# A change to a kernel

A Trainium2 kernel in raw Bass. Each change is traced through the code before it is run; then its result is given, and at the end why.

## The inputs

From the reference program:

~~~python
D_MODEL = 1024
BATCH = 1
SEQ = 256
DEPTH = 1
CHUNK = 64
D_RNN = 1024
RNN_BLOCKS = 16
RNN_BLOCK_DIM = D_RNN // RNN_BLOCKS
CONV_WIDTH = 4
LRU_C = 8.0
N_HEADS = 16
N_KV_HEADS = 4
HEAD_DIM = 64
D_ATTN = N_HEADS * HEAD_DIM
D_KV = N_KV_HEADS * HEAD_DIM
IDX_HEADS = 8
IDX_DIM = 64
TOPK_MAX = 256
D_FF = 4 * D_MODEL
N_BRANCHES = 2
EPS = 1e-6
SPLITS = (D_RNN, D_RNN, D_ATTN, D_KV, D_KV, IDX_HEADS * IDX_DIM, IDX_DIM, IDX_HEADS, N_BRANCHES * D_MODEL)
D_IN = D_RNN + D_RNN + D_ATTN + D_KV + D_KV + IDX_HEADS * IDX_DIM + IDX_DIM + IDX_HEADS + N_BRANCHES * D_MODEL
ATTN_HEADS = 4
QK_DIM = 64
V_DIM = 2 * QK_DIM
ATTN_WIDTH = ATTN_HEADS * V_DIM
ROPE_DIM = QK_DIM // 4
ROPE_THETA = 500000.0
Q_BLOCK = 128
HYENA_WIDTH = D_MODEL // 2
HYENA_ORDER = 2
FILTER_BANDS = 16
FILTER_EMB = 2 * FILTER_BANDS + 1
FILTER_HIDDEN = 64
DECAY_TARGET = 1e-2
FAST_DECAY_PCT = 0.3
SLOW_DECAY_PCT = 1.5
Q_COLS = ATTN_HEADS * 2 * QK_DIM
K_COLS = ATTN_HEADS * 2 * QK_DIM
def setup_inputs(seed=0):
    out = dict(first_inputs(seed))
    for name, value in second_inputs(seed + 1).items():
        if name != "x":
            out[name + "_2"] = value
    return out
def setup_inputs(seed=0):
    import zlib
    import numpy as np
    out = dict(_drawn_inputs(seed))
    spreads = {}
    factors = {'norm1_w': 2.788,
     'rg_ba': 8.0,
     'rg_bx': 8.0,
     'q_norm_w': 8.0,
     'k_norm_w': 8.0,
     'idx_k_norm_w': 3.891,
     'gate_b': 8.0,
     'norm2_w': 2.713,
     'norm1_g_2': 6.416,
     'short_conv_b_2': 8.0,
     'q_norm_g_2': 35.842,
     'k_norm_g_2': 42.098,
     'lambda_q1_2': 64.0,
     'lambda_k1_2': 32.542,
     'lambda_q2_2': 6.429,
     'lambda_k2_2': 200.0,
     'subln_g_2': 58.568,
     'filt_w1_2': 3.664,
     'filt_b1_2': 8.0,
     'filt_w2_2': 3.409,
     'filt_b2_2': 8.0,
     'filt_w3_2': 3.402,
     'filt_b3_2': 8.0,
     'filt_w_out_2': 3.257,
     'filt_freq_2': 8.0,
     'norm2_g_2': 23.841}
    for name, (base, spread) in spreads.items():
        noise = np.random.default_rng([zlib.crc32(name.encode()), seed]).standard_normal(out[name].shape)
        drawn = base * np.exp(spread * noise) if base else spread * noise
        out[name] = __import__('jax').numpy.asarray(drawn.astype(out[name].dtype))
    for name, factor in factors.items():
        out[name] = (out[name] * factor).astype(out[name].dtype)
    return out
~~~

## The kernel

This version passes the check below. Parts that the changes do not touch are left out, as marked.

~~~python
import math
from contextlib import ExitStack
import numpy as np
import concourse.bass as bass
from concourse import mybir
F32 = mybir.dt.float32
F32R = mybir.dt.float32r
ALU = mybir.AluOpType
ACT = mybir.ActivationFunctionType
AX = mybir.AxisListType
P = 128
T = 256
TT = T // P
D = 1024
KD = D // P
KV_HEADS, DH = 4, 64
TOP_K = 64
IDX_HEADS = 8
EPS = 1e-6
SC1 = DH ** -0.5
# ... lines 21 to 47 left out
def constants():
# ... lines 49 to 87 left out
    parts = [("ident", np.eye(P)), ("mean_d", np.full((P, P), 1 / D)), ("mean_64", half),
# ... lines 89 to 97 left out
def two_layers(nc, I, table, cols, out):
    with ExitStack() as ctx:
        sems = {}
        def S(name):
            if name not in sems:
                sems[name] = ctx.enter_context(nc.semaphore(name.replace(" ", "_")))
            return sems[name]
# ... lines 105 to 113 left out
        xT, hT = xh[:, 0:KD, :], xh[:, KD:2 * KD, :]
        with nc.sbuf_tensor("parts", [P, 8192], F32R) as parts:
            pass
        parts_room = sb("parts_room", [P, 8192])
        h_part = [parts[:, i * KD * T:(i + 1) * KD * T].rearrange("p (k t) -> p k t", k=KD) for i in range(2)]
        w_part = [parts[:, 4096 + i * 2048:6144 + i * 2048].rearrange("p (b k c) -> p b k c", b=PIECES, k=PIECE)
                  for i in range(2)]
        sqr = sb("sqr", [P, 2, 512])
        roots_room = sb("roots_room", [P, 1024])
        root, rstd = roots_room[:, 0:512], roots_room[:, 512:1024]
        hid3 = sb("hid3", [64, T])
        small = sb("small", [P, 256])
# ... lines 126 to 132 left out
        bank = [ctx.enter_context(nc.psum_tensor(f"bank{b}", [P, 512], F32)) for b in range(8)]
        emptied = [S(f"bank{b} emptied") for b in range(8)]
# ... lines 135 to 137 left out
        def V(name, k=0):
            return vec[:, VEC[name] + k:VEC[name] + k + 1]
# ... lines 140 to 150 left out
        def pair(v):
            return v.rearrange("p (a b) -> p a b", a=2)
        ident, mean_d, mean_64, mean_128 = C("ident"), C("mean_d"), C("mean_64"), C("mean_128")
# ... lines 154 to 158 left out
        eps = small[:, 0:1]
        mx = small[:, 8:12]
        nmx = small[:, 12:16]
        rsum = small[:, 20:24]
        lru_c = small[:, 24:32]
        lw = [small[:, 32 + 8 * i:40 + 8 * i] for i in range(6)]
        iw = small[:, 80:96]
        lam = small[:, 96:104]
        mx8 = small[:, 104:112]
        slot = small[:, 144:176]
        rowsq = small[:, 192:200]
        rowsum = small[:, 200:202]
        rowroot = small[:, 202:204]
        rowscale = small[:, 204:206]
        expert_norm = small[:, 184:192]
# ... lines 174 to 179 stand in the diff
        vrows = area(2048, 2, P)
        xsquared = area(4128, 2, D)
        xnormed = area(6176, 2, D)
        rnn = area(0, 8, T + 4)
        decay_a = area(0, 8, T)
        xc = area(2080, 8, T)
        ra = area(4128, 8, T)
        ri = area(6176, 8, T)
        gate = area(8224, 8, T)
        qT = area(10272, 8, T)
        yatt = qT
# ... lines 191 to 195 left out
        score = area(16416, 2, T)
        work = area(16928, 2, T)
        iwrows = work[0:IDX_HEADS, 0, :]
# ... lines 199 to 203 left out
        prob = area(21600, 4, T)
# ... lines 205 to 216 left out
        fsq = sqr
# ... lines 218 to 249 left out
        hh = sqr.rearrange("p a b -> p (a b)")
# ... lines 251 to 317 left out
        for name, key in (("qn", "q_norm_w"), ("kn", "k_norm_w"), ("ikn", "idx_k_norm_w"), ("qn2", "q_norm_g_2"),
                          ("kn2", "k_norm_g_2"), ("fb1", "filt_b1_2"), ("fb2", "filt_b2_2"), ("fb3", "filt_b3_2"),
                          ("freq", "filt_freq_2")):
            vec_loads.append((name, I[key]))
        vec_loads.append(("subln", I["subln_g_2"]))
        vec_loads = ([v for v in vec_loads if VEC[v[0]] < ROWS_A], [v for v in vec_loads if VEC[v[0]] >= ROWS_A])
        block = ctx.enter_context(nc.Block())
        use = [0] * 8
        bank_of, dense_at, used_at = {}, {}, {}
# ... lines 327 to 333 stand in the diff
        first_piece = {nh: HALF_PIECES * s for s, nh in enumerate(split_halves)}
        FF_PIECES = HALF_PIECES * len(split_halves)
        FF_IN_PIECES = 8 * UNIT_PIECES
        L2_PIECES = FF_PIECES + 2 * FF_IN_PIECES
        for s, nh in enumerate([(L2 + n, h) for n in range(10) for h in range(2)]):
            first_piece[nh] = L2_PIECES + HALF_PIECES * s
            split_halves.append(nh)
        @block.tensor
        def _(pe):
            def take(b, job):
                if use[b]:
                    pe.wait_ge(emptied[b], use[b])
                use[b] += 1
                bank_of[job] = (b, use[b])
                return bank[b]
            def wait_taken(job):
                b, n = bank_of[job]
                pe.wait_ge(emptied[b], n)
            def mm(o, l, r, first=True, last=True):
                return nc.tensor.matmul(o, lhsT=l, rhs=r, start=first, stop=last)
# ... lines 354 to 358 left out
            def dense_bank(job):
                b = seq["bank"] % 4
                seq["bank"] += 1
                return take(b, job)
            def dense_done(ins, job):
                seq["dense"] += 1
                dense_at[job] = ("dense", seq["dense"])
                used_at[job[0]] = ("dense", seq["dense"])
                ins.then_inc(S("dense"), 1)
            def dense(n, h, src, nk=8):
                if h == 0:
                    slot_ready(n)
                w = slot_view(n, nk)
                ps = dense_bank((n, h))
                for t in range(2):
                    for k in range(nk):
                        c = (2 * h + t) * P
                        last = mm(ps[:, t * T:t * T + T], w[:, k, c:c + P], src[:, k, :], k == 0, k == nk - 1)
                dense_done(last, (n, h))
            def dense_split(n, h, h_set):
                ps = dense_bank((n, h))
                for t in range(2):
                    for q in range(KD // PIECE):
                        p = first_piece[(n, h)] + 2 * t + q
                        pe.wait_ge(S("pieces split"), p + 1)
                        for k in range(PIECE):
                            kk = PIECE * q + k
                            if t == 0:
                                pe.wait_ge(S("h split"), KD * h_set + kk + 1)
                            for m, (a, b) in enumerate(((0, 0), (0, 1), (1, 0))):
                                last = mm(ps[:, t * T:t * T + T], w_part[a][:, p % PIECES, k, :], h_part[b][:, kk, :],
                                          kk == 0 and m == 0, kk == KD - 1 and m == 2)
                        last.then_inc(S("pieces used"), 1)
                dense_at[(n, h)] = ("pieces used", p + 1)
                used_at[n] = ("pieces split", p + 1)
            def token_split(n, h_set, between):
                pss = [dense_bank((n, t)) for t in range(TT)]
                for k in range(KD):
# ... lines 397 to 399 left out
                    for t in range(TT):
                        for m, (a, b) in enumerate(((0, 0), (0, 1), (1, 0))):
                            last = mm(pss[t][:, :], h_part[a][:, k, t * P:t * P + P],
# ... lines 403 to 407 left out
                for t in range(TT):
                    dense_at[(n, t)] = ("pieces used", p + 1)
                used_at[n] = ("pieces split", p + 1)
            def token_major(n, h, t, src, lo, hi):
                w = slot_view(n, 8)
                ps = bank[bank_of[(n, h)][0]]
                o = ps[:, t * T:t * T + hi - lo] if hi - lo == T else ps[:, :]
                for k in range(KD):
                    last = mm(o, src[:, k, t * P:t * P + P], w[:, k, lo:hi], k == 0, k == KD - 1)
                return last
            def norm_stats(n, src, counter, counts):
                ps = take(5, ("stats", n))
                for k in range(KD):
                    pe.wait_ge(S(counter), counts[k])
                    last = mm(ps[:, 0:T], mean_d, src[:, k, :], k == 0, k == KD - 1)
                last.then_inc(S("norm stats"), 1)
            def head_stats(i, n=512):
                ps = take(7, ("heads", i))
                pe.wait_ge(S("head squares"), i + 1)
                mm(ps[:, 0:n], mean_64, sqr[:, i % 2, 0:n]).then_inc(S("head stats"), 1)
            pe.wait_ge(S("identity loaded"), 16)
            pe.wait_ge(S("norm loaded"), 16)
            ps = take(0, "norm")
            nc.tensor.transpose(ps[:, 0:KD], vrows[0:KD, 0, :], ident[0:KD, 0:KD]).then_inc(S("norm turned"), 1)
            for t in range(TT):
                pe.wait_ge(S(f"x {t} loaded"), 16)
            for b in range(4):
                ps = take(4 + b, ("x", b))
                for k in (2 * b, 2 * b + 1):
                    for t in range(TT):
# ... lines 438 to 440 left out
            for b in range(4):
                ps = take(b, ("h", b))
                for t in range(TT):
# ... lines 444 to 449 left out
            def turn_vectors(s, n):
# ... lines 451 to 455 left out
                ps = take(7, ("vec", s))
                nc.tensor.transpose(ps[:, 0:n], vrows[0:n, s, :], ident[0:n, 0:n]).then_inc(S(f"vectors {s} turned"), 1)
            def filter_layer(l):
# ... lines 459 to 464 left out
                ps = take(6, ("filter", l))
                mm(ps[0:64, 0:T], w, src).then_inc(S("filter layer"), 1)
            for b in range(4):
                wait_taken(("h", b))
            dense(0, 0, hT)
# ... lines 470 to 473 left out
            dense_bank((0, 1))
            for t in range(TT):
                last = token_major(0, 1, t, hT, 256, 512)
            dense_done(last, (0, 1))
            pe.wait_ge(S("indexer weights loaded"), 16)
            ps = take(4, "ik")
            for k in range(KD):
                last = mm(ps[0:72, 0:T], ikiw[:, k, :], hT[:, k, :], k == 0, k == KD - 1)
# ... lines 482 to 488 stand in the diff
            pe.wait_ge(S("iw rows"), 1)
            ps = take(5, "iw")
            for t in range(TT):
# ... lines 492 to 499 stand in the diff
                if a == 0:
                    wait_taken("ik")
# ... lines 502 to 523 stand in the diff
                pe.wait_ge(S("keys padded"), 8)
                wait_taken((2 + g // 2, g % 2))
                for i in range(2):
                    ps = take(4 + i, ("att", a, i))
                    mm(ps[:, 0:2 * keys], qT[:, 2 * g + i, q * P:q * P + P], kpad[:, g, :, 0:keys])\
                        .then_inc(S("att scores"), 1)
            def att_turn(a):
                pe.wait_ge(S("probs"), a + 1)
                for kt in range(a % 2 + 1):
                    ps = take(6 + kt, ("turn", a, kt))
                    for j in range(4):
                        last = nc.tensor.transpose(ps[:, j * P:j * P + P], prob[:, j, kt * P:kt * P + P], ident)
                    last.then_inc(S(f"probs turned {kt}"), 1)
            def att_out(a):
# ... lines 538 to 541 left out
                ps = take(7, ("out", a))
                for h in range(2):
                    for kt in range(q + 1):
                        last = mm(ps[64 * h:64 * h + 64, 0:T], vtok[:, kt, g * 64:g * 64 + 64],
# ... lines 546 to 549 left out
            for a in range(8):
                dense_split(*halves.pop(0), 0)
# ... lines 552 to 554 left out
                if a % 2:
                    dense_split(*halves.pop(0), 0)
                att_out(a)
            for k in range(KD):
# ... lines 559 to 561 left out
                ps = take(4 + k % 4, ("rg", k))
                mm(ps[:, 0:T], wa[:, k, :], xc[:, k, :])
                mm(ps[:, T:2 * T], wx[:, k, :], xc[:, k, :]).then_inc(S("rg"), 1)
            for a in range(8):
                wait_taken(("out", a))
            for n in (12, 13):
                for h in range(2):
                    dense(n, h, yatt)
            def filters(o):
                for jt in range(2):
                    for d in range(2):
                        ps = take(4 + 2 * jt + d, ("filter out", o, jt, d))
                        c = o * 1024 + d * 512
                        mm(ps[:, :], hid3[0:64, jt * P:jt * P + P], fwo[0:64, c:c + 512]).then_inc(S("filter out"), 1)
            def spectrum(o):
                pe.wait_ge(S("filter halves"), 2 * (o + 1))
                for m in range(5):
                    ps = take((4, 6, 7)[m % 3], ("spec", o, m))
                    src = fdif if m in (2, 3) else fsum
                    for jt in range(2):
                        if m < 4:
                            last = mm(ps[:, :], fwd[:, jt, m * P:m * P + P], src[:, o, jt, :], jt == 0, jt == 1)
                        else:
                            last = mm(ps[0:1, :], fwd[:, jt, T:T + 1], src[:, o, jt, :], jt == 0, jt == 1)
# ... lines 586 to 589 left out
            dense_split(14, 0, 1)
            dense_split(14, 1, 1)
            filters(1)
            dense_split(15, 0, 1)
            dense_split(15, 1, 1)
            pe.wait_ge(S("late tables loaded"), 16)
            spectrum(0)
            dense_split(16, 0, 2)
            dense_split(16, 1, 2)
            spectrum(1)
            dense_split(17, 0, 2)
            dense_split(17, 1, 2)
# ... lines 602 to 640 left out
            def rope(i):
                wait_taken((L2 + 3 + i // 2, i % 2))
                ps = take(6 if i == 2 else 7, ("rope", i))
                mm(ps[:, :], C("perm"), rot_q[:, i, :] if i < 2 else rot).then_inc(S("rotated"), 1)
            def q_stats(i):
                ps = take(7, ("q stats", i))
                pe.wait_ge(S("head squares"), 7 + i)
# ... lines 648 to 651 left out
                last.then_inc(S("head stats"), 1)
# ... lines 653 to 698 left out
            def att2_scores(a):
                h, q = a // 2, a % 2
                pe.wait_ge(S("heads roped"), 3 + h // 2)
                ps = take(4, ("att2", a))
                mm(ps[:, :], q2[:, h, q * P:q * P + P], kpad2[:, h, :, :]).then_inc(S("att2 scores"), 1)
# ... lines 704 to 717 left out
            def sub_stats(i):
                pe.wait_ge(S("out2 squares"), 2 * i + 2)
                ps = dense_bank(("sub", i))
                mm(ps[:, :], mean_128, sqr[:, i, :]).then_inc(S("sub stats"), 1)
# ... lines 722 to 884 left out
        def _(sp):
# ... lines 886 to 944 left out
            for h in range(2):
                for t in range(TT):
# ... lines 947 to 952 left out
        def _(act):
            A = nc.scalar.activation
            linked = [0]
            def link(ins):
                linked[0] += 1
                ins.then_inc(S("act link"), 1)
                act.wait_ge(S("act link"), linked[0])
            def empty(ins, job):
                ins.then_inc(emptied[bank_of[job][0]], 1)
            def wait_taken(job):
                act.wait_ge(emptied[bank_of[job][0]], bank_of[job][1])
            def ps(job):
                return bank[bank_of[job][0]]
# ... lines 966 to 970 left out
            A(xroot[:, 0:1], eps, ACT.Sqrt).then_inc(S("first root"), 1)
            act.wait_ge(S("x 0 loaded"), 16)
            A(xsquared[:, 0, :], xtok[:, 0, :], ACT.Square, accum_out=xsq[:, 0:1]).then_inc(S("x squares"), 1)
            act.wait_ge(S("x squares"), 1)
            act.wait_ge(S("x squares by vector"), 1)
            A(xroot, xsq, ACT.Sqrt, scale=1.0 / D, bias=eps).then_inc(S("x root"), 1)
            act.wait_ge(S("x scale"), 1)
            A(xnormed[:, 0, :], xtok[:, 0, :], ACT.Copy, scale=xscale[:, 0:1]).then_inc(S("x 0 scaled"), 1)
            wait_taken("norm")
            for b in (0, 2):
                act.wait_ge(S("h turned"), b + 1)
                for i in range(2):
                    k = 2 * b + i
                    ins = A(hT[:, k, :], bank[b][:, i * T:i * T + T], ACT.Copy, scale=V("norm1", k))
                empty(ins, ("h", b))
            for b in (1, 3):
                act.wait_ge(S("x turned"), b + 1)
                empty(A(xT[:, 2 * b:2 * b + 2, :], pair(bank[4 + b][:, :]), ACT.Copy), ("x", b))
            def squares(ahead):
                for k in range(KD):
                    if k == KD - 2:
                        ahead()
                    act.wait_ge(emptied[k % 2], at["ff out"][k % 2] + 1 + k // 2)
                    A(hT[:, k, :], xT[:, k, :], ACT.Square).then_inc(S("squares"), 1)
            roots = [0]
            def root_of(job, n, counter, count, rows_in=P):
                act.wait_ge(S(counter), count)
                if roots[0]:
                    act.wait_ge(S("rstd"), roots[0])
                roots[0] += 1
                empty(A(root[0:rows_in, 0:n], ps(job)[0:rows_in, 0:n], ACT.Sqrt, bias=eps[0:rows_in]), job)
# ... lines 1002 to 1004 left out
            def head_square(i, src, n=512):
                if i >= 2:
                    act.wait_ge(S("head stats"), i - 1)
                A(sqr[:, i % 2, 0:n], src, ACT.Square).then_inc(S("head squares"), 1)
            def half(n, h):
                act.wait_ge(*done((n, h)))
                p = ps((n, h))
                if n == 0 and h == 0:
                    head_square(0, p[:, :])
                elif n == 0:
                    empty(A(vtok, pair(p[:, :]), ACT.Copy), (n, h))
                elif n == 1:
# ... lines 1017 to 1023 stand in the diff
                        act.wait_ge(S("pads set"), 1)
                    empty(A(rnn[:, k:k + 2, 4:T + 4], pair(p[:, :]), ACT.Copy), (n, h))
                elif n in (6, 7):
                    k = 4 * (n - 6) + 2 * h
                    empty(A(gate[:, k:k + 2, :], pair(p[:, :]), ACT.Copy), (n, h))
                elif n in (8, 9, 10, 11):
                    k = 4 * (n - 8) + 2 * h
                    if n == 8 and h == 0:
                        act.wait_ge(S("bias ready"), 2)
                    dst = gates_r[:, k:k + 2, :] if k < 8 else gates_a[:, k - 8:k - 6, :]
                    empty(A(dst, pair(p[:, :]), ACT.Copy), (n, h))
            def round_piece(i, p, first, start):
# ... lines 1036 to 1040 left out
                A(w_part[0][:, p % PIECES], piece_of(n, p), ACT.Copy).then_inc(S("pieces rounded"), 1)
            def round_half(s):
                n, h = split_halves[s]
                for p in range(HALF_PIECES * h, HALF_PIECES * (h + 1)):
                    round_piece(0, p, n, first_piece[(n, 0)])
            def round_next(pieces, first, start):
                for p in range(pieces):
                    round_piece(0, p, first, start)
            def round_h(src, counter, counts):
# ... lines 1050 to 1057 stand in the diff
            act.wait_ge(S("ik"), 1)
# ... lines 1059 to 1072 stand in the diff
                for side in range(2):
                    A(kpad[64 * side:64 * side + 64, g, side, :],
                      knorm[64 * (g % 2):64 * (g % 2) + 64, (g // 2) * T:(g // 2) * T + T], ACT.Copy)\
                        .then_inc(S("keys padded"), 1)
            def index_relu(a):
                act.wait_ge(S("index scores"), a + 1)
                if a >= 2:
# ... lines 1080 to 1110 stand in the diff
                act.wait_ge(S("probs turned 0"), a + 1)
                if a:
                    act.wait_ge(S("att out"), a)
                empty(A(probT[:, 0, :], ps(("turn", a, 0))[:, :], ACT.Copy), ("turn", a, 0))
                if a % 2:
                    if a < 7:
                        round_half(next(ahead))
                    half(*halves.pop(0))
                wait_taken((4 + a // 4, (a // 2) % 2))
                A(xc[:, a, :], rnn[:, a, 1:T + 1], ACT.Identity, scale=V("conv_w", a), bias=V("conv_b", a))\
                    .then_inc(S("first tap"), 1)
            for k in range(KD):
                act.wait_ge(S("rg"), k + 1)
                p = ps(("rg", k))
                A(ra[:, k, :], p[:, 0:T], ACT.Sigmoid, bias=V("ba", k))
                empty(A(ri[:, k, :], p[:, T:2 * T], ACT.Sigmoid, bias=V("bx", k)), ("rg", k))
            act.wait_ge(S("conv"), 8)
            act.wait_ge(S("decay rate"), 2)
            for k in range(KD):
                wait_taken(("rg", k))
                A(decay_a[:, k, :], ra[:, k, :], ACT.Exp, scale=lru_c[:, k:k + 1])
                A(ra[:, k, :], ra[:, k, :], ACT.Tanh, scale=lw[5][:, k:k + 1]).then_inc(S("decays"), 1)
# ... lines 1133 to 1136 left out
            for h in range(2):
                act.wait_ge(S("one less squares"), h + 1)
                A(xc[:, 4 * h:4 * h + 4, :], xc[:, 4 * h:4 * h + 4, :], ACT.Sqrt).then_inc(S("input scale"), 1)
            def take_spectrum(o):
                for m in range(5):
                    act.wait_ge(S("spectrum"), 5 * o + m + 1)
                    if m < 4:
                        ins = A(spec[:, o, m, :], ps(("spec", o, m))[:, :], ACT.Copy)
                    else:
                        wait_taken(("spec", o, 2))
                        ins = A(spec[0:1, o, 2, :], ps(("spec", o, 4))[0:1, :], ACT.Copy)
                    empty(ins, ("spec", o, m))
            for n, gates, c in ((10, gates_a, 8), (8, gates_r, 0)):
                for j in range(4):
                    wait_taken((n + j // 2, j % 2))
                for k in range(KD):
                    ins = A(gates[:, k, :], gates[:, k, :], ACT.Sigmoid, bias=V("gate_b", c + k))
                ins.then_inc(S("first gates opened"), 1)
            round_half(LATE + 0)
            round_h(gate, "y rnn", [1 + k // 4 for k in range(KD)])
            for s in range(1, 5):
                round_half(LATE + s)
            round_h(merged, "merged", [1 + k // 2 for k in range(KD)])
            take_spectrum(0)
            round_half(LATE + 5)
            round_half(LATE + 6)
            take_spectrum(1)
            round_half(LATE + 7)
            def round_x(k):
                wait_taken((16 + k // 4, (k // 2) % 2))
                A(ff_part[0][:, k, :], xT[:, k, :], ACT.Copy, scale=V("norm2", k)).then_inc(S("h rounded"), 1)
# ... lines 1168 to 1174 left out
            A(lam[:, 2:4], lam[:, 0:2], ACT.Exp).then_inc(S("lambda exp"), 1)
            def ff_bank(i, j, to):
# ... lines 1177 to 1181 left out
                A(relu2[:, j % 2, :], bank[j][:, :], ACT.Relu).then_inc(emptied[j], 1)
                act.wait_ge(emptied[j], i + (at["ff in"][j] + 1))
                A(f_part[0][:, bass.ds(i * 8 + 2 * j, 2), :], pair(relu2[:, j % 2, :]), ACT.Square)\
                    .then_inc(S("hidden rounded"), 1)
# ... lines 1186 to 1188 left out
            for h in range(2):
                A(xsq2[:, 4 * h:4 * h + 4, :], xT[:, 4 * h:4 * h + 4, :], ACT.Square).then_inc(S("squares of x"), 1)
# ... lines 1191 to 1214 left out
            def q_roots(i):
                act.wait_ge(S("head stats"), 7 + i)
# ... lines 1217 to 1247 left out
            for a in range(8):
                h, q = a // 2, a % 2
                act.wait_ge(S("maxima2"), a + 1)
                for m in range(2):
                    ins = A(prob2[:, m, :], ps(("att2", a))[:, m * T:m * T + T], ACT.Exp, bias=nmx[:, m:m + 1],
                            scale=q_scale[:, 2 * a + m:2 * a + m + 1], accum_out=rsum[:, m:m + 1])
# ... lines 1254 to 1264 left out
                if q:
                    act.wait_ge(S("att2 out"), h + 1)
                    act.wait_ge(S("head stats"), 10)
                    A(sqr[:, h // 2, (h % 2) * T:(h % 2) * T + T], ps(("out2", h))[:, 0:T], ACT.Square)\
                        .then_inc(S("out2 squares"), 1)
# ... lines 1270 to 1277 left out
            for j in range(4):
# ... lines 1279 to 1282 left out
                ins.then_inc(S("row squares"), 1)
                if j == 0:
                    A(rowroot[:, 0:1], eps, ACT.Sqrt).then_inc(S("root table"), 1)
            act.wait_ge(S("root table"), 1)
            act.wait_ge(S("row sums"), 1)
            A(rowroot, rowsum, ACT.Sqrt, scale=1.0 / D, bias=eps).then_inc(S("row roots"), 1)
            act.wait_ge(S("maxima2"), 9)
            for t in range(TT):
                empty(A(aff[:, t, :], ps(("logits", t))[:, 0:EXPERTS], ACT.Exp, bias=nmx[:, t:t + 1],
                        scale=rowscale[:, t:t + 1], accum_out=rsum[:, t:t + 1]), ("logits", t))
            for j in range(4):
                wait_taken(("x2", j))
            for t in range(TT):
                A(un[:, t, :], x2[:, t, :], ACT.Copy, scale=rowscale[:, t:t + 1]).then_inc(S("un ready"), 1)
# ... lines 1297 to 1301 left out
            with act.Fori(0, GROUPS, 1) as g:
# ... lines 1303 to 1305 left out
                A(spread, bank[4][:, 0:T], ACT.Copy).then_inc(emptied[4], 1)
                act.wait_ge(S("expert block"), g * BLOCKS + GATE_BLOCKS)
                for h in range(2):
                    A(hs[:, 512 * h:512 * h + 512], bank[h][:, :], ACT.Silu).then_inc(emptied[h], 1)
                act.wait_ge(S("hh turned"), g * 2 + 1)
                A(hhT[:, 0:4, :], bank[4][:, :].rearrange("p (k s) -> p k s", k=4), ACT.Copy).then_inc(emptied[4], 1)
                act.wait_ge(S("expert block"), g * BLOCKS + BLOCKS)
                A(eo[:, 0:512], bank[4][:, :], ACT.Copy).then_inc(emptied[4], 1)
        @block.vector
        def _(dve):
            X = nc.vector
            linked = [0]
            def link(ins):
                linked[0] += 1
                ins.then_inc(S("dve link"), 1)
                dve.wait_ge(S("dve link"), linked[0])
            def empty(ins, job):
                ins.then_inc(emptied[bank_of[job][0]], 1)
            def wait_taken(job):
                dve.wait_ge(emptied[bank_of[job][0]], bank_of[job][1])
            def ps(job):
                return bank[bank_of[job][0]]
# ... lines 1328 to 1331 left out
            X.tensor_tensor_reduce(xsquared[:, 1, :], xtok[:, 1, :], xtok[:, 1, :], 1.0, 0.0, ALU.mult, ALU.add, xsq[:, 1:2])\
                .then_inc(S("x squares by vector"), 1)
            dve.wait_ge(S("x root"), 1)
            X.reciprocal(xscale, xroot).then_inc(S("x scale"), 1)
            dve.wait_ge(S("x scale"), 1)
            X.tensor_scalar(xnormed[:, 1, :], xtok[:, 1, :], xscale[:, 1:2], None, ALU.mult).then_inc(S("x 1 scaled"), 1)
            for b in (1, 3):
                dve.wait_ge(S("h turned"), b + 1)
                for i in range(2):
                    k = 2 * b + i
                    ins = X.tensor_scalar(hT[:, k, :], bank[b][:, i * T:i * T + T], V("norm1", k), None, ALU.mult)
                empty(ins, ("h", b))
            for b in (0, 2):
                dve.wait_ge(S("x turned"), b + 1)
                empty(X.tensor_copy(xT[:, 2 * b:2 * b + 2, :], pair(bank[4 + b][:, :])), ("x", b))
# ... lines 1347 to 1353 left out
            def rate():
                dve.wait_ge(S("lambda exp"), 1)
                link(X.tensor_scalar(s_, e, 2.0, None, ALU.add))
                link(X.reciprocal(s_, s_))
                link(X.tensor_tensor(s_, s_, e, ALU.mult))
                link(X.tensor_tensor(qq, s_, s_, ALU.mult))
                link(X.tensor_scalar(pp, qq, 1.0 / 19, None, ALU.mult))
                for d in (17, 15, 13, 11, 9, 7, 5, 3):
                    link(X.scalar_tensor_tensor(pp, pp, 1.0 / d, qq, ALU.add, ALU.mult))
                link(X.scalar_tensor_tensor(pp, pp, 1.0, s_, ALU.add, ALU.mult))
                link(X.scalar_tensor_tensor(pp, pp, 2.0, y, ALU.mult, ALU.add))
                X.tensor_scalar(lru_c, pp, -8.0, None, ALU.mult).then_inc(S("decay rate"), 1)
                X.tensor_scalar(neg, pp, 8.0, None, ALU.mult).then_inc(S("decay rate"), 1)
            def invert(n, job):
                dve.drain()
                wait_taken(job)
                X.reciprocal(rstd[:, 0:n], root[:, 0:n]).then_inc(S("rstd"), 1)
                inverted[0] += 1
                dve.wait_ge(S("rstd"), inverted[0])
            inverted = [0]
            def filter_argument(l):
# ... lines 1375 to 1381 left out
                empty(X.tensor_scalar(t, ps(("filter", l))[0:64, 0:T], V(f"fb{l + 1}")[0:64], V("freq")[0:64], ALU.add, ALU.mult),
# ... lines 1383 to 1389 left out
            def rest_of_piece(i, p, first, start):
                n = first + p // UNIT_PIECES
                dve.wait_ge(S("pieces rounded"), i * 16 + (start + p + 1))
                X.tensor_tensor(w_part[1][:, p % PIECES], piece_of(n, p), w_part[0][:, p % PIECES].bitcast(F32),
                                ALU.subtract).then_inc(S("pieces split"), 1)
            def rest_of_half(s):
                n, h = split_halves[s]
                for p in range(HALF_PIECES * h, HALF_PIECES * (h + 1)):
                    rest_of_piece(0, p, n, first_piece[(n, 0)])
            def rest_of_next(pieces, first, start):
                for p in range(pieces):
                    rest_of_piece(0, p, first, start)
            def rest_of_h(src, h_set, k):
                dve.wait_ge(S("h rounded"), KD * h_set + k + 1)
                X.tensor_tensor(h_part[1][:, k, :], src[:, k, :], h_part[0][:, k, :].bitcast(F32), ALU.subtract)\
                    .then_inc(S("h split"), 1)
# ... lines 1406 to 1418 stand in the diff
                ins = X.scalar_tensor_tensor(ikpad[64 * h:64 * h + 64, h, :], ps("ik")[0:64, 0:T], V("ikn")[0:64],
                                             rstd[0:64, 0:T], ALU.mult, ALU.mult)
# ... lines 1421 to 1429 stand in the diff
                wait_taken(("index", a))
                for i in range(2):
                    w = iw[:, 8 * q + 2 * t + i:8 * q + 2 * t + i + 1]
                    src = far if t == 0 and i == 0 else score
                    ins = X.scalar_tensor_tensor(score[:, q, 0:keys], relu[:, a % 2, i * keys:(i + 1) * keys], w,
                                                 src[:, q, 0:keys], ALU.mult, ALU.add)
                    if i == 0:
# ... lines 1437 to 1470 stand in the diff
                if a:
                    dve.wait_ge(S(f"probs turned {(a - 1) % 2}"), a if a % 2 else a // 2)
                for i in range(2):
                    dve.wait_ge(S("att scores"), 2 * a + i + 1)
                    for half_ in range(2):
                        j = 2 * half_ + i
                        ins = X.tensor_tensor_reduce(prob[:, j, 0:keys], ps(("att", a, i))[:, half_ * keys:(half_ + 1) * keys],
                                                     work[:, q, 0:keys], 1.0, FAR, ALU.add, ALU.max, mx[:, j:j + 1])
# ... lines 1479 to 1485 stand in the diff
                keys = P * (q + 1)
                dve.wait_ge(S("exps"), 4 * a + 4)
                link(X.reciprocal(rsum, rsum))
                for j in range(4):
                    ins = X.tensor_scalar(prob[:, j, 0:keys], prob[:, j, 0:keys], rsum[:, j:j + 1], None, ALU.mult)
                ins.then_inc(S("probs"), 1)
                rest_of_half(next(ahead))
                if q:
# ... lines 1494 to 1496 left out
                if a < 7:
                    maxima(a + 1)
                if q and a < 7:
                    rest_of_half(next(ahead))
                dve.wait_ge(S("att out"), a + 1)
                empty(X.tensor_copy(yatt[:, 2 * g:2 * g + 2, q * P:q * P + P], pair(ps(("out", a))[:, 0:T])), ("out", a))
                dve.wait_ge(S("first tap"), a + 1)
                for j in range(1, 4):
                    ins = X.scalar_tensor_tensor(xc[:, a, :], rnn[:, a, 1 + j:1 + j + T], V("conv_w", 8 * j + a),
# ... lines 1506 to 1509 left out
            def split_norm(n, name, h_set):
                invert(T, ("stats", n))
                for k in range(KD + 1):
                    if k < KD:
                        X.scalar_tensor_tensor(hT[:, k, :], xT[:, k, :], V(name, k), rstd[:, 0:T], ALU.mult, ALU.mult)\
                            .then_inc(S("normed"), 1)
                    if k:
                        rest_of_h(hT, h_set, k - 1)
            for h in range(2):
# ... lines 1519 to 1524 left out
                X.scalar_tensor_tensor(flat(xc[:, sl, :]), flat(xc[:, sl, :]), 1.0, flat(ra[:, sl, :]), ALU.add, ALU.mult)\
                    .then_inc(S("one less squares"), 1)
            for h in range(2):
                sl = slice(4 * h, 4 * h + 4)
                dve.wait_ge(S("input scale"), h + 1)
# ... lines 1530 to 1553 left out
            for j in range(4):
                n, h = 12 + j // 2, j % 2
                dve.wait_ge(*done((n, h)))
                empty(X.tensor_tensor(merged[:, 2 * j:2 * j + 2, :], pair(ps((n, h))[:, :]), gates_a[:, 2 * j:2 * j + 2, :],
                                      ALU.mult), (n, h))
            rest_of_half(LATE + 0)
            for k in range(KD):
                dve.wait_ge(S("y rnn"), 1 + k // 4)
                rest_of_h(gate, 1, k)
            dve.wait_ge(S("late tables loaded"), 16)
            for j in range(4):
                filter_window(j // 2, j % 2)
                rest_of_half(LATE + j + 1)
                n, h = 14 + j // 2, j % 2
                dve.wait_ge(*done((n, h)))
                empty(X.tensor_tensor(pair(sqr[:, j % 2, :]), pair(ps((n, h))[:, :]), gates_r[:, 2 * j:2 * j + 2, :],
                                      ALU.mult), (n, h))
                wait_taken((n, h))
                X.tensor_tensor(merged[:, 2 * j:2 * j + 2, :], merged[:, 2 * j:2 * j + 2, :], pair(sqr[:, j % 2, :]),
# ... lines 1573 to 1576 left out
            def rest_of_x(k):
                dve.wait_ge(S("h rounded"), 3 * KD + k + 1)
# ... lines 1579 to 1603 left out
            def ff_bank(i, j, to):
# ... lines 1605 to 1612 left out
                dve.wait_ge(S("hidden rounded"), i * 4 + (j + 1))
# ... lines 1614 to 1621 left out
            dve.wait_ge(S("norm stats"), 1)
            empty(X.tensor_scalar(root[:, 0:T], ps(("stats", 1))[:, 0:T], EPS, None, ALU.add), ("stats", 1))
            wait_taken(("stats", 1))
            link(X.reciprocal(rstd[:, 0:T], root[:, 0:T]))
            def ff_out_tile(i, c, to):
# ... lines 1627 to 1632 left out
                X.tensor_tensor(sqr[:, c, 0:T], bank[c][:, 0:T], rstd[:, 0:T], ALU.mult).then_inc(S("hidden scaled"), 1)
                dve.wait_ge(S("hidden scaled"), i * 2 + (c + 1))
                X.tensor_tensor(xk, sqr[:, c, 0:T].unsqueeze(1), xk, ALU.add).then_inc(emptied[c], 1)
# ... lines 1636 to 1663 left out
            def finish_rope(i):
# ... lines 1665 to 1669 left out
                if i < 2:
                    X.tensor_tensor(q2[:, 2 * i:2 * i + 2, :], pair(r), pair(rot2), ALU.add).then_inc(S("heads roped"), 1)
                else:
# ... lines 1673 to 1676 left out
                    ins.then_inc(S("heads roped"), 1)
                dve.wait_ge(S("heads roped"), i + 1)
# ... lines 1679 to 1708 left out
            for i in range(2):
                wait_taken(("q stats", i))
# ... lines 1711 to 1785 left out
            def keep_tokens(j):
                dve.wait_ge(S("row squares"), j + 1)
# ... lines 1788 to 1795 left out
            dve.wait_ge(S("row squares"), 4)
            X.tensor_reduce(rowsum, rowsq.rearrange("p (t j) -> p t j", j=4), AX.X, ALU.add).then_inc(S("row sums"), 1)
            dve.wait_ge(S("logits"), 1)
            for t in range(TT):
                X.tensor_reduce(mx[:, t:t + 1], ps(("logits", t))[:, 0:EXPERTS], AX.X, ALU.max).then_inc(S("maxima of logits"), 1)
            dve.wait_ge(S("maxima of logits"), 2)
            dve.wait_ge(S("row roots"), 1)
            link(X.reciprocal(rowscale, rowroot))
            X.scalar_tensor_tensor(nmx[:, 0:2], mx[:, 0:2], -1.0, rowscale, ALU.mult, ALU.mult).then_inc(S("maxima2"), 1)
# ... lines 1805 to 1811 left out
            E = slice(0, EXPERTS)
            cur = ps("affT")[E, 0:T]
            for _r in range(CAP // 8):
# ... lines 1815 to 1821 left out
                cur = tw[E, :]
# ... lines 1823 to 1846 left out
            with dve.Fori(0, GROUPS, 1) as g:
# ... lines 1848 to 1860 left out
                X.tensor_copy(hhT[:, 4:8, :], bank[5][:, :].rearrange("p (k s) -> p k s", k=4)).then_inc(emptied[5], 1)
                dve.wait_ge(S("expert block"), g * BLOCKS + BLOCKS)
                X.tensor_copy(eo[:, 512:1024], bank[5][:, :]).then_inc(emptied[5], 1)
                for h in range(2):
                    for t in range(TT):
# ... lines 1866 to 1868 left out
                        X.tensor_tensor(xx, bank[b][:, :], xx, ALU.add).then_inc(emptied[b], 1)
        @block.gpsimd
        def _(pool):
# ... lines 1872 to 1874 left out
            G.memset(eps, EPS).then_inc(S("constants set"), 1)
# ... lines 1876 to 1915 left out
~~~

## The check

Each version is built for the chip and then run in the instruction-level simulator with its race detector on. The run must end, and the outputs must be finite and agree with the reference within bounds. A version can fail by a data race, a semaphore race, a deadlock, NaN or inf, wrong values, a read of memory that it has not written, or a refusal by the build. The simulator fills memory that was never written with NaN and refuses most reads of bytes that still belong to an earlier tile.

## Change 1, to the kernel above

~~~diff
--- before.py
+++ after.py
@@ -174,6 +174,8 @@
         xsq = small[:, 208:210]
         xroot = small[:, 210:212]
         xscale = small[:, 212:214]
+        q1_root = small[:, 112:144]
+        q1_scale = small[:, 214:246]
         q_root = small[:, 112:128]
         q_scale = small[:, 128:144]
         xtok = area(0, 2, D)
@@ -327,7 +329,8 @@
         seq = {"bank": 0, "dense": 0}
         def done(job):
             return S(dense_at[job][0]), dense_at[job][1]
-        split_halves = [(n, h) for n in range(6, 12) for h in range(2)]
+        split_halves = [(n, h) for n in range(1, 12) for h in range(2)]
+        EARLY = 10
         LATE = len(split_halves)
         split_halves += [(n, h) for n in (14, 15, 16, 17) for h in range(2)]
         HALF_PIECES = 2 * KD // PIECE
@@ -482,7 +485,7 @@
             last.then_inc(S("ik"), 1)
             head_stats(0)
             filter_layer(1)
-            dense(1, 0, hT)
+            dense_split(1, 0, 0)
             ps = take(7, ("heads", 1))
             pe.wait_ge(S("head squares"), 2)
             mm(ps[0:64, 0:T], mean_64[0:64, 0:64], sqr[0:64, 1, 0:T]).then_inc(S("head stats"), 1)
@@ -492,8 +495,18 @@
                 last = nc.tensor.transpose(ps[:, IDX_HEADS * t:IDX_HEADS * t + IDX_HEADS], iwrows[:, t * P:t * P + P],
                                            ident[0:IDX_HEADS, 0:IDX_HEADS])
             last.then_inc(S("iw"), 1)
-            dense(1, 1, hT)
+            dense_split(1, 1, 0)
             filter_layer(2)
+            def q1_stats(i):
+                if i == 0:
+                    take(7, "q1 stats")
+                ps = bank[7]
+                pe.wait_ge(S("head squares"), 3 + i)
+                for j in range(2):
+                    for t in range(TT):
+                        c, at_c = j * T + t * P, 8 * i + 4 * t + 2 * j
+                        last = mm(ps[:, at_c:at_c + 2], sqr[:, i % 2, c:c + P], mean_64[:, 0:P:64])
+                last.then_inc(S("head stats"), 1)
             def index_scores(a):
                 q, t = a // 4, a % 4
                 keys = P * (q + 1)
@@ -502,22 +515,22 @@
                 wait_taken((1, t // 2))
                 ps = take(4 + a % 4, ("index", a))
                 mm(ps[:, 0:2 * keys], iqT[:, t, q * P:q * P + P], ikpad[:, :, 0:keys]).then_inc(S("index scores"), 1)
-            dense(2, 0, hT)
+            dense_split(2, 0, 0)
             for a in range(4):
                 index_scores(a)
-            dense(2, 1, hT)
-            head_stats(2)
+            dense_split(2, 1, 0)
+            q1_stats(0)
             for a in range(4, 8):
                 index_scores(a)
-            dense(3, 0, hT)
-            head_stats(3)
-            dense(3, 1, hT)
-            head_stats(4)
-            dense(4, 0, hT)
-            head_stats(5)
-            dense(4, 1, hT)
-            dense(5, 0, hT)
-            dense(5, 1, hT)
+            dense_split(3, 0, 0)
+            q1_stats(1)
+            dense_split(3, 1, 0)
+            q1_stats(2)
+            dense_split(4, 0, 0)
+            q1_stats(3)
+            dense_split(4, 1, 0)
+            dense_split(5, 0, 0)
+            dense_split(5, 1, 0)
             def att_scores(a):
                 g, q = a // 2, a % 2
                 keys = P * (q + 1)
@@ -1017,7 +1030,9 @@
                     empty(A(iqT[:, 2 * h:2 * h + 2, :], pair(p[:, :]), ACT.Copy), (n, h))
                 elif n in (2, 3):
                     i = 2 + 2 * (n - 2) + h
+                    k = 4 * (n - 2) + 2 * h
                     head_square(i, p[:, :])
+                    empty(A(qT[:, k:k + 2, :], pair(p[:, :]), ACT.Copy, scale=V("qn")), (n, h))
                 elif n in (4, 5):
                     k = 4 * (n - 4) + 2 * h
                     if k == 0:
@@ -1050,8 +1065,13 @@
                 for k in range(KD):
                     act.wait_ge(S(counter), counts[k])
                     A(h_part[0][:, k, :], src[:, k, :], ACT.Copy).then_inc(S("h rounded"), 1)
+            for b in range(4):
+                wait_taken(("h", b))
+            for k in range(KD):
+                A(h_part[0][:, k, :], hT[:, k, :], ACT.Copy).then_inc(S("h rounded"), 1)
             hidden_sine(0)
             half(0, 0)
+            round_half(0)
             half(0, 1)
             act.wait_ge(S("lambda ready"), 1)
             A(lw[1], lw[1], ACT.Exp).then_inc(S("lambda exp"), 1)
@@ -1059,14 +1079,12 @@
             A(sqr[0:64, 1, 0:T], ps("ik")[0:64, 0:T], ACT.Square).then_inc(S("head squares"), 1)
             root_of(("heads", 0), 512, "head stats", 1)
             hidden_sine(1)
+            round_half(1)
             half(1, 0)
             root_of(("heads", 1), T, "head stats", 2, 64)
+            round_half(2)
             half(1, 1)
             hidden_sine(2)
-            for b in range(4):
-                wait_taken(("h", b))
-            for k in range(KD):
-                A(h_part[0][:, k, :], hT[:, k, :], ACT.Copy).then_inc(S("h rounded"), 1)
             act.wait_ge(S("pads set"), 1)
             wait_taken((0, 0))
             for g in range(KV_HEADS):
@@ -1080,31 +1098,37 @@
                     act.wait_ge(S("index sums"), a - 1)
                 n = 2 * P * (a // 4 + 1)
                 empty(A(relu[:, a % 2, 0:n], ps(("index", a))[:, 0:n], ACT.Relu), ("index", a))
+            round_half(3)
             half(2, 0)
             for a in range(4):
                 index_relu(a)
+            round_half(4)
             half(2, 1)
-            root_of(("heads", 2), 512, "head stats", 3)
             for a in range(4, 8):
                 index_relu(a)
+            round_half(5)
             half(3, 0)
-            root_of(("heads", 3), 512, "head stats", 4)
+            round_half(6)
             half(3, 1)
-            root_of(("heads", 4), 512, "head stats", 5)
+            round_half(7)
             half(4, 0)
-            root_of(("heads", 5), 512, "head stats", 6)
+            act.wait_ge(S("head stats"), 6)
+            empty(A(q1_root, ps("q1 stats")[:, 0:32], ACT.Sqrt, bias=eps), "q1 stats")
+            round_half(8)
             half(4, 1)
+            round_half(9)
             half(5, 0)
-            round_half(0)
+            round_half(EARLY)
             half(5, 1)
             halves = [(n, h) for n in range(6, 12) for h in range(2)]
-            ahead = iter(range(1, LATE))
+            ahead = iter(range(EARLY + 1, LATE))
             for a in range(8):
                 g, q = a // 2, a % 2
                 keys = P * (q + 1)
                 act.wait_ge(S("maxima"), a + 1)
                 for j in range(4):
-                    A(prob[:, j, 0:keys], prob[:, j, 0:keys], ACT.Exp, bias=nmx[:, j:j + 1], scale=SC1,
+                    c = 8 * g + 4 * q + 2 * (j % 2) + j // 2
+                    A(prob[:, j, 0:keys], prob[:, j, 0:keys], ACT.Exp, bias=nmx[:, j:j + 1], scale=q1_scale[:, c:c + 1],
                       accum_out=rsum[:, j:j + 1]).then_inc(S("exps"), 1)
                 round_half(next(ahead))
                 half(*halves.pop(0))
@@ -1406,13 +1430,17 @@
             dve.wait_ge(S("vectors 1 turned"), 1)
             empty(X.tensor_copy(vec[:, ROWS_A:], ps(("vec", 1))[:, 0:ROWS_B]), ("vec", 1))
             wait_taken(("vec", 1))
+            for k in range(KD):
+                wait_taken(("h", k // 2))
+                rest_of_h(hT, 0, k)
             filter_argument(0)
-            rate()
+            rest_of_half(0)
             invert(512, ("heads", 0))
             empty(X.scalar_tensor_tensor(knorm, ps((0, 0))[:, :], V("kn"), rstd[:, :], ALU.mult, ALU.mult), (0, 0))
             dve.wait_ge(S("ik"), 1)
             X.tensor_copy(iwrows, ps("ik")[64:72, 0:T]).then_inc(S("iw rows"), 1)
             filter_argument(1)
+            rest_of_half(1)
             invert(T, ("heads", 1))
             dve.wait_ge(S("pads set"), 1)
             for h in range(2):
@@ -1421,9 +1449,10 @@
             empty(ins, "ik")
             dve.wait_ge(S("iw"), 1)
             empty(X.tensor_scalar(iw, ps("iw")[:, 0:16], IDX_SCALE, None, ALU.mult), "iw")
+            rest_of_half(2)
             filter_argument(2)
-            for k in range(KD):
-                rest_of_h(hT, 0, k)
+            rest_of_half(3)
+            rate()
             def index_sum(a):
                 q, t = a // 4, a % 4
                 keys = P * (q + 1)
@@ -1437,34 +1466,39 @@
                         link(ins)
                 ins.then_inc(S("index sums"), 1)
                 dve.wait_ge(S("index sums"), a + 1)
-            def select_keys(q):
+            def select_rounds(q, rounds):
                 keys = P * (q + 1)
                 w = work[:, q, 0:keys]
-                cur = score[:, q, 0:keys]
-                for _r in range(TOP_K // 8):
+                for r in rounds:
+                    cur = w if r else score[:, q, 0:keys]
                     link(X.max(mx8, cur))
                     link(X.match_replace(w, mx8, cur, TAKEN))
-                    cur = w
+            def key_bias(q):
+                w = work[:, q, 0:P * (q + 1)]
                 X.tensor_scalar(w, w, TAKEN, FAR, ALU.not_equal, ALU.mult).then_inc(S("bias ready"), 1)
                 dve.wait_ge(S("bias ready"), q + 1)
-            def q_norm(n, h):
-                i = 2 + 2 * (n - 2) + h
-                invert(512, ("heads", i))
-                k = 4 * (n - 2) + 2 * h
-                empty(X.scalar_tensor_tensor(qT[:, k:k + 2, :], pair(ps((n, h))[:, :]), V("qn"), pair(rstd[:, :]),
-                                             ALU.mult, ALU.mult), (n, h))
             for a in range(4):
                 index_sum(a)
-            q_norm(2, 0)
+            rest_of_half(4)
             for a in range(4, 8):
                 index_sum(a)
-            q_norm(2, 1)
-            q_norm(3, 0)
-            q_norm(3, 1)
-            select_keys(0)
-            select_keys(1)
-            rest_of_half(0)
-            ahead = iter(range(1, LATE))
+            rest_of_half(5)
+            select_rounds(0, range(0, 4))
+            rest_of_half(6)
+            select_rounds(0, range(4, 8))
+            key_bias(0)
+            rest_of_half(7)
+            wait_taken("q1 stats")
+            link(X.reciprocal(q1_scale, q1_root))
+            link(X.tensor_scalar(q1_scale, q1_scale, SC1, None, ALU.mult))
+            select_rounds(1, range(0, 2))
+            rest_of_half(8)
+            select_rounds(1, range(2, 5))
+            rest_of_half(9)
+            select_rounds(1, range(5, 8))
+            key_bias(1)
+            rest_of_half(EARLY)
+            ahead = iter(range(EARLY + 1, LATE))
             def maxima(a):
                 g, q = a // 2, a % 2
                 keys = P * (q + 1)
@@ -1479,7 +1513,9 @@
                     empty(ins, ("att", a, i))
                 for i in range(2):
                     wait_taken(("att", a, i))
-                X.tensor_scalar(nmx, mx, -SC1, None, ALU.mult).then_inc(S("maxima"), 1)
+                X.scalar_tensor_tensor(pair(nmx), pair(mx), -1.0,
+                                       q1_scale[:, 8 * g + 4 * q:8 * g + 4 * q + 4].rearrange("p (i s) -> p s i", i=2),
+                                       ALU.mult, ALU.mult).then_inc(S("maxima"), 1)
             maxima(0)
             for a in range(8):
                 g, q = a // 2, a % 2
~~~

### Trace

1. The hunks, in order.
 - `small`: new `q1_root` at 112:144 and `q1_scale` at 214:246.
 - `split_halves` starts at n = 1; `EARLY = 10`; the `LATE` indices grow by 10.
 - PE: `dense(1, 0, hT)` and `dense(1, 1, hT)` become `dense_split`; `q1_stats` is defined and takes bank 7.
 - PE: n = 2..5 become `dense_split`; `head_stats(2..5)` become `q1_stats(0..3)`.
 - ACT `half` for n = 2, 3: square, then a scaled copy to `qT` that empties the bank.
 - ACT: the rounding of `hT` into `h_part[0]` moves ahead of `hidden_sine(0)`; `round_half(0..10)` is interleaved; the `root_of` calls for heads 2..5 are replaced by one Sqrt from `"q1 stats"`; Exp takes `q1_scale`.
 - DVE: `rest_of_h` moves up, `rest_of_half(0..10)` is interleaved, `rate()` moves down, `q_norm` goes, key selection is cut into rounds, `q1_scale` is computed, and `nmx` uses it.

2. New names in `small`. `q1_scale` ends at 246 of 256, and 214 follows `xscale` at 212:214. `q1_root` covers `q_root` and `q_scale`, whose printed uses are in the second layer. `q1_root` is written by the Sqrt before DVE passes `wait_taken("q1 stats")` and runs the reciprocal. No printed line puts another early tenant on either range.

3. Piece arithmetic. `dense_split` walks `2 * t + q` with q up to `KD // PIECE`, so two pieces per t, PIECE = 4 and HALF_PIECES = 4. `w_part` has 2048 columns, 4 × 128 per piece, so PIECES = 4: one half fits at a time. Half s = 0 is (1, 0), pieces 0..3; s = 1 is (1, 1), pieces 4..7; s = 10 is (6, 0), which is EARLY. `ahead` starting at EARLY + 1 therefore continues with (6, 1). The wait on `"pieces used"` inside `round_piece` is left out; it is taken as guarding slot reuse.

4. Does the early start stall? ACT rounds `hT` after `wait_taken(("h", b))` for all four banks; DVE runs `rest_of_h` after the same waits and `"h rounded"`. ACT `round_half(0)` follows `half(0, 0)`, DVE `rest_of_half(0)` follows `filter_argument(0)`, and PE reaches `dense_split(1, 0, 0)` after `filter_layer(1)`, which needs only the first sine. ACT `round_half(1)` needs pieces 0..3 used; that PE call supplies them. `round_half(2)` needs `dense_split(1, 1, 0)`, which waits on `"iw rows"` (issued before `filter_argument(1)`) and on `rest_of_half(1)`. Each lies earlier on its queue, so this part moves.

5. `rate()` after `rest_of_half(3)`: its wait is `"lambda exp"` ≥ 1, from an ACT line after `half(0, 1)`. That comes ahead of `round_half(3)` on ACT, so nothing circles. Its results are awaited by `"decay rate"` ≥ 2 much later.

6. Head squares. Count 1 comes from (0, 0), count 2 from `ik`, count 3 from `head_square(2)` in `half(2, 0)`. `q1_stats(0)` waits for 3 and reads `sqr[:, 0, ...]`, the buffer of i = 2. `head_square(4)` overwrites that buffer after `"head stats"` ≥ 3, which is `q1_stats(0)`'s increment. The parity and counts agree. The outputs occupy columns 8i + 4t + 2j, two each, ending at 32. Each is a complete one-matmul group in its own columns, and the Trainium skill's PSUM page says a first matmul clears bits and not data, so earlier columns survive.

7. Scale layout: Exp uses c = 8g + 4q + 2(j % 2) + j // 2. In `maxima`, j = 2·half_ + i, and `q1_scale` viewed `p (i s) -> p s i` pairs s = half_ with i. For j = 2 both give offset 1. The layout closes.

8. Bank 7 over time. `take` reads `if use[b]: pe.wait_ge(emptied[b], use[b])`, then increments `use[b]`. `q1_stats` takes bank 7 once, at i = 0, and holds it for all four calls. Who else takes bank 7 between i = 0 and i = 3? `index_scores(a)` has `take(4 + a % 4, ("index", a))`: a = 3 and a = 7 give bank 7.

9. The PE order is: `index_scores(0..3)`, `dense_split(2, 1, 0)`, `q1_stats(0)`, `index_scores(4..7)`, `dense_split(3, 0, 0)`, `q1_stats(1)`, and so on. At `q1_stats(0)`, let `use[7]` be u after `("index", 3)`; the take waits for emptied[7] ≥ u, which `index_relu(3)` supplies, and leaves `use[7]` = u + 1. `index_scores(4)`, `(5)` and `(6)` take banks 4, 5 and 6, emptied by earlier relus. `index_scores(7)` takes bank 7 and waits for emptied[7] ≥ u + 1.

10. Who makes increment u + 1? The only release of that job is `empty(A(q1_root, ps("q1 stats")[:, 0:32], ACT.Sqrt, bias=eps), "q1 stats")`. On ACT it stands after `half(4, 0)` and after `act.wait_ge(S("head stats"), 6)`. Heads 0 and 1 give 2, so 6 requires `q1_stats(3)`, which PE issues after `dense_split(4, 0, 0)`, behind `index_scores(7)`.

11. Could ACT arrive there another way? Before the Sqrt, ACT runs `for a in range(4, 8): index_relu(a)`, and a = 7 waits for `"index scores"` ≥ 8, the increment of the blocked matmul. ACT therefore stops there. DVE stops in `index_sum(7)` on `wait_taken(("index", 7))`. No other job holding bank 7 remains outstanding to add a stray increment. In the removed code, `root_of(("heads", 2), 512, "head stats", 3)` released bank 7 directly after `half(2, 1)`, ahead of relu 4; that release left with the block.

12. Remaining places. The `qT` copy follows the square of the same PSUM tile on ACT and releases the bank at its end. `select_rounds` takes `score` only for r = 0, and its calls cover rounds 0..7 for each q. Early contents of `parts_room`, if any, are in left-out lines.

13. Weighing: the circle PE `index_scores(7)` → emptied[7] → ACT Sqrt → `"head stats"` 6 → PE `q1_stats(3)` is met on every schedule, since each link is a semaphore wait or program order on one queue. The forecast is a run that stops with PE, ACT and DVE all waiting; no competing certain fault was found earlier.

Verdict before the run: it deadlocks (chance of passing: 3 in 100).

### Result

The version deadlocked.

~~~text
DeadlockException: Deadlock detected!
simulate(): machine quiescent with 11 timeline(s) still parked — deadlock:
  Core 0: PE waits for ACT, ACT waits for PE.
  The program has branches, so an instruction said to be still to come may never run.
  Core 0: PE is stuck at I-443 (Matmult, kernel.py:356): bank7_emptied (Sem107) is 6 and must be >= 7. ACT I-6060 (Activation, kernel.py:1100) would add 1, but comes 1 instruction after I-6059, where ACT is stuck; 31 more instructions would add to it.
  Core 0: ACT is stuck at I-6059 (EventSemaphore, just before kernel.py:1100): index_scores (Sem150) is 7 and must be >= 8. PE I-443 (Matmult, kernel.py:356) would add 1, but PE is stuck at it.
  Core 0: PL is stuck at I-9251 (EventSemaphore, just before kernel.py:1925): att_out (Sem155) is 0 and must be >= 8. PE I-908 (Matmult, kernel.py:356) would add 1, but comes 376 instructions after I-443, where PE is stuck; 7 more instructions would add to it.
  Core 0: DVE is stuck at I-7525 (TensorScalarPtr, kernel.py:1463): bank7_emptied (Sem107) is 6 and must be >= 8. ACT I-6060 (Activation, kernel.py:1100) would add 1, but comes 1 instruction after I-6059, where ACT is stuck; 31 more instructions would add to it.
  Core 0: SP is stuck at I-5631 (DMACopy, kernel.py:911): pieces_split (Sem145) is 20 and must be >= 24. DVE I-7530 (TensorTensor, kernel.py:14
~~~

## Trying a fix

Steps 8 to 11 found this circle: PE I-443 is `index_scores(7)` at bank7_emptied 6 of 7, ACT waits for index_scores 8. Moving `q1_stats(0)` behind the second index loop makes `index_relu(7)` the release before its take.

~~~diff
--- before.py
+++ after.py
@@ -520,7 +520,7 @@
                 index_scores(a)
             dense_split(2, 1, 0)
-            q1_stats(0)
             for a in range(4, 8):
                 index_scores(a)
+            q1_stats(0)
             dense_split(3, 0, 0)
             q1_stats(1)
~~~

`index_scores(7)` then needs only the release by `index_relu(3)`. ACT meets the wait of `head_square(4)` for head stats 3 after `index_relu(7)`, so `q1_stats(0)` can run before it and `sqr[:, 0]` still holds i = 2. Later stats counts stay the same. The remaining risk is a fault hidden behind the stop: an early tenant of `qT` or `small`, or a wait in a left-out line. The printed queues otherwise close. Chance of passing: 82 in 100.

The patched version passed the check.

The pass confirms that the circle is gone and that no second fault stood behind it in the simulator; the patched version was not run on a chip. The patch cures the fault: all four `q1_stats` calls keep their one tenancy and their order. It gives up only the chance for `q1_stats(0)` to run ahead of the last four index jobs. The left-out waits named as a risk did not stop the run.

## Why change 1 failed

`take` makes each tenant of a bank wait for every earlier tenant's `empty`, so a release must not stand on its queue behind work that needs a later tenant, nor wait for work that PE issues behind a later tenant's `take`. The Sqrt did both: it stood behind `index_relu(7)`, and its wait for `"head stats"` ≥ 6 needs `q1_stats(3)`, behind `index_scores(7)` on PE. Moving the Sqrt alone ahead of the relus would have left the second circle. Before the change, `root_of(("heads", 2), ...)` released bank 7 ahead of relu 4. A chip would hang too: the waits are real, and the Trainium skill's page on debugging hangs lists unsatisfiable semaphore waits as a cause.

The trace in hindsight. The forecast of the trace was right. Steps 8 to 11 decided it, and they hold.

Step 3 rested in part on `PIECE` and `PIECES`, whose values are not printed. The message supports its four pieces per half: `pieces_split` is 20 after `rest_of_half(0)` to `rest_of_half(4)`. Its guard on slot reuse is in left-out lines. Step 4 rested on the left-out body of `filter_layer`; the first run went past those points to index job 7, which settles that the early start moves. The patched version then ran to its end, so the rest of the interleaving moves as well.

To carry over. When a change holds one PSUM bank across several producer calls and moves its release later, list every other job that takes that bank in between, and check two things: the release does not stand behind a consumer of one of them on its own queue, and it does not wait for a producer call that is issued behind one of their takes.
